# A change to a kernel

A Trainium2 kernel in Tile for eight cores. Each change is traced through the code before it is run; then its result is given, and at the end why.

## The inputs

From the reference program:

~~~python
D_MODEL = 1024
BATCH = 1
SEQ = 256
DEPTH = 2
N_A_LAYERS = DEPTH // 2
N_B_LAYERS = DEPTH - N_A_LAYERS
D_FF = 4 * D_MODEL
NORM_EPS = 1e-6
CHUNK = 128
SGU_WIDTH = D_MODEL
SGU_GROUPS = 8
SGU_GROUP_DIM = SGU_WIDTH // SGU_GROUPS
N_HEADS = 16
N_KV_HEADS = 4
HEADS_PER_GROUP = N_HEADS // N_KV_HEADS
HEAD_DIM = D_MODEL // N_HEADS
CMP_BLOCK = 32
CMP_STRIDE = 16
CMP_HIDDEN = 4 * HEAD_DIM
SEL_BLOCK = 64
N_SELECT = 16
WINDOW = 512
Q_BLOCK = 16
N_BRANCH = 3
FORCE_SCORE = 1e4
kernel_name = 'yoco_gmlp_nsa_hybrid'
_drawn_inputs = setup_float32
def setup_float32(seed: int = 0) -> dict:
    key = jax.random.key(0)
    ks = jax.random.split(key, 32)
    f32 = jnp.float32
    D = D_MODEL
    n = lambda k, shape, s: jax.random.normal(k, shape, f32) * s
    HD = N_HEADS * HEAD_DIM
    return {
        'x': n(ks[0], (BATCH, SEQ, D), 1.0),
        'c': n(ks[1], (BATCH, D), 1.0),
        'ada_w': n(ks[2], (DEPTH, D, 6 * D), D ** -0.5),
        'ada_b': n(ks[3], (DEPTH, 6 * D), 0.05),
        'norm_g': 1.0 + n(ks[4], (DEPTH, 4, D), 0.1),
        'a_w_in': n(ks[5], (N_A_LAYERS, D, 2 * SGU_WIDTH), D ** -0.5),
        'a_ln_g': 1.0 + n(ks[6], (N_A_LAYERS, SGU_WIDTH), 0.1),
        'a_ln_b': n(ks[7], (N_A_LAYERS, SGU_WIDTH), 0.05),
        'a_w_s': n(ks[8], (N_A_LAYERS, SGU_GROUPS, CHUNK, CHUNK), CHUNK ** -0.5),
        'a_b_s': 1.0 + n(ks[9], (N_A_LAYERS, SGU_GROUPS, CHUNK), 0.1),
        'a_w_out': n(ks[10], (N_A_LAYERS, SGU_WIDTH, D), SGU_WIDTH ** -0.5),
        'kv_ada_w': n(ks[11], (D, 2 * D), D ** -0.5),
        'kv_ada_b': n(ks[12], (2 * D,), 0.05),
        'kv_norm_g': 1.0 + n(ks[13], (D,), 0.1),
        'kv_w': n(ks[14], (D, 2 * N_BRANCH * N_KV_HEADS * HEAD_DIM), D ** -0.5),
        'cmp_pos': n(ks[15], (2, CMP_BLOCK, HEAD_DIM), 0.5),
        'cmp_w1': n(ks[16], (2, CMP_BLOCK * HEAD_DIM, CMP_HIDDEN), (CMP_BLOCK * HEAD_DIM) ** -0.5),
        'cmp_b1': n(ks[17], (2, CMP_HIDDEN), 0.05),
        'cmp_w2': n(ks[18], (2, CMP_HIDDEN, HEAD_DIM), CMP_HIDDEN ** -0.5),
        'cmp_b2': n(ks[19], (2, HEAD_DIM), 0.05),
        'b_w_in': n(ks[20], (N_B_LAYERS, D, HD + N_BRANCH * N_HEADS), D ** -0.5),
        'b_w_out': n(ks[21], (N_B_LAYERS, HD, D), HD ** -0.5),
        'ff_w_in': n(ks[22], (DEPTH, D, D_FF), D ** -0.5),
        'ff_w_out': n(ks[23], (DEPTH, D_FF, D), D_FF ** -0.5),
    }
def setup_float32(seed=0):
    import zlib
    import numpy as np
    out = dict(_drawn_inputs(seed))
    spreads = {}
    factors = {'a_ln_b': 3.981, 'cmp_b1': 6.759, 'cmp_b2': 3.673}
    for name, (base, spread) in spreads.items():
        noise = np.random.default_rng([zlib.crc32(name.encode()), seed]).standard_normal(out[name].shape)
        drawn = base * np.exp(spread * noise) if base else spread * noise
        out[name] = __import__('jax').numpy.asarray(drawn.astype(out[name].dtype))
    for name, factor in factors.items():
        out[name] = (out[name] * factor).astype(out[name].dtype)
    return out
def setup_inputs():
    return {k: jnp.asarray(v).astype(jnp.bfloat16) for k, v in setup_float32(0).items()}
~~~

## The kernel

This version passes the check below. Parts that the changes do not touch are left out, as marked.

~~~python
import math
from concourse import mybir
import concourse.bass as bass
AF = mybir.ActivationFunctionType
ALU = mybir.AluOpType
AX = mybir.AxisListType
BF = mybir.dt.bfloat16
F32 = mybir.dt.float32
GROUPS = [list(range(8))]
ALL = ("core_a", "core_b", "hbm")
EPS = 1e-6
NEG = -1e30
def input_shard_spec():
    return {
        "c": (None, ALL),
        "ada_w": (None, ALL, None),
        "kv_ada_w": (ALL, None),
        "a_ln_g": (None, ALL),
        "a_ln_b": (None, ALL),
        "a_w_s": (None, ALL, None, None),
        "a_b_s": (None, ALL, None),
        "a_w_out": (None, ALL, None),
# ... lines 23 to 31 left out
def kernel(tc, ins, outs):
    nc = tc.nc
    out = outs[0]
    V, S, G, T = nc.vector, nc.scalar, nc.gpsimd, nc.tensor
# ... lines 36 to 39 left out
    with tc.sbuf_pool(name="w", bufs=1) as wp, tc.sbuf_pool(name="a", bufs=1) as sp, \
# ... lines 41 to 43 left out
        def sb(name, shape, dt=BF):
            return sp.tile(shape, dt, name=name)
        def big(name, shape, dt=BF):
            return bp.tile(shape, dt, name=name)
        def acc(shape, dt=F32):
            return pa.tile(shape, dt, name="acc")
        def acc2(shape, dt=F32):
            return pb.tile(shape, dt, name="tp")
        def after(i, dep):
            if dep is not None:
                tc.add_manual_dep(i.ins, dep.ins.name, mybir.DependencyInfo(
                    mybir.DependencyClass.Sync, mybir.DependencyReason.DATA), reason="paced load")
        def dma(dst, src, dep=None, eng=None):
            after((eng or nc.sync).dma_start(out=dst, in_=src), dep)
        def wt(name, shape, dt=BF):
            return wp.tile(shape, dt, name=name)
        def coll(outs_, n):
            return tc.collective(replica_groups=GROUPS, shared_outs=outs_, sems=n)
# ... lines 62 to 66 left out
        xa = wt("xa", [128, 2, 1024])
        dma(xa[:, 0], ins["x"][0, 0:128, :])
        dma(xa[:, 1], ins["x"][0, 128:256, :])
        vrow = wt("vrow", [23, 1024])
        dma(vrow[0:8], ins["norm_g"].rearrange("l q d -> (l q) d"), eng=nc.scalar)
        dma(vrow[8:20], ins["ada_b"].rearrange("l (q d) -> (l q) d", d=1024), eng=nc.scalar)
        dma(vrow[20:22], ins["kv_ada_b"].rearrange("(q d) -> q d", d=1024), eng=nc.scalar)
        dma(vrow[22:23], ins["kv_norm_g"].rearrange("(o d) -> o d", o=1), eng=nc.scalar)
        awin = wt("awin", [128, 8, 256])
        awv = ins["a_w_in"][0].rearrange("(p c) f -> p c f", c=8)
        dma(awin[:, :, 128:256], awv[:, :, bass.ds(1024 + 128 * pid, 128)])
        ones = sb("ones", [128, 256])
        V.memset(ones[:], 1.0)
        zer = sb("zer", [128, 128])
        V.memset(zer[:], 0.0)
        ident = sb("ident", [128, 128])
        G.affine_select(out=ident[:], in_=ones[:, 0:128], pattern=[[-1, 128]], compare_op=ALU.is_equal, fill=0.0,
                        base=0, channel_multiplier=1)
        cmask = sb("cmask", [128, 128])
        G.affine_select(out=cmask[:], in_=zer[:], pattern=[[-1, 128]], compare_op=ALU.is_ge, fill=NEG,
                        base=0, channel_multiplier=1)
        xmask = sb("xmask", [128, 2, 16])
        for k in range(2):
            G.affine_select(out=xmask[:, k, :], in_=zer[:, 0:16], pattern=[[-16, 16]], compare_op=ALU.is_ge,
                            fill=NEG, base=128 * k - 31, channel_multiplier=1)
        V.memset(xmask[:, :, 15:16], -1e29)
        epst = sb("epst", [128, 1], F32)
        V.memset(epst[:], EPS)
        le8 = sb("le8", [128, 1], F32)
        V.memset(le8[:], math.log(8.0 * EPS))
        cT = sb("cT", [128, 16])
        V.memset(cT[:], 0.0)
        warm_ps = pw.tile([128, 512], F32, name="warm")
        def warm(n):
            for _ in range(n):
                T.matmul(warm_ps[:, 0:256], lhsT=ones[:, 0:128], rhs=ones[:], start=True, stop=True)
        ce = sb("ce", [128, 1], F32)
        S.activation(ce[:], c_sb[:], AF.Exp, scale=-1.0)
        V.tensor_scalar(out=ce[:], in0=ce[:], scalar1=1.0, scalar2=None, op0=ALU.add)
        V.reciprocal(out=ce[:], in_=ce[:])
        cact = sb("cact", [128, 1])
        V.tensor_tensor(out=cact[:], in0=ce[:], in1=c_sb[:], op=ALU.mult)
        def mods_mm(name, srcs):
            n = 8 * len(srcs)
            ps = acc2([128, n])
            for i, w in enumerate(srcs):
                for k in range(8):
                    T.matmul(ps[:, 8 * i + k:8 * i + k + 1], lhsT=w[:, k::8], rhs=cact[:], start=True, stop=True)
            part = sb(name + "p", [128, n], F32)
            ci = V.tensor_copy(out=part[:], in_=ps[:])
            ev = sb(name + "e", [128, 8, n], F32)
            return part, ev, ci
        def mods_sum(name, ev, n, biases):
            m = sb(name, [128, n], F32)
            V.tensor_reduce(out=m[:], in_=ev[:].rearrange("p r f -> p f r"), axis=AX.X, op=ALU.add)
            for lo, q0, nq in biases:
                V.tensor_tensor(out=m[:, lo:lo + 8 * nq].rearrange("p (q c) -> p q c", c=8),
                                in0=m[:, lo:lo + 8 * nq].rearrange("p (q c) -> p q c", c=8),
                                in1=vt[:, :, q0:q0 + nq].rearrange("p c q -> p q c"), op=ALU.add)
            return m
        def scale_of(name, sc, q):
            s = sb(name, [128, 8], F32)
            V.scalar_tensor_tensor(out=s[:], in0=sc, scalar=1.0, in1=vt[:, :, q], op0=ALU.add, op1=ALU.mult)
            return s
        def gate_of(name, gm, q):
            s = sb(name, [128, 8], F32)
            V.tensor_tensor(out=s[:], in0=gm, in1=vt[:, :, q], op=ALU.mult)
            return s
        def bcopy(name, src):
            s = sb(name, [128, 8])
            V.tensor_copy(out=s[:], in_=src)
            return s
        def ada(w, q):
            return w[:, 1024 * q:1024 * q + 1024]
# ... lines 141 to 143 left out
        V.tensor_copy(out=vsel2[:], in_=vsel[:, bass.ds((vpid // 2) * 2, 1), :].rearrange("p o f -> p (o f)"))
        warm(18)
        m0ap, m0ae, ci = mods_mm("m0a", [ada(ada0, 0), ada(ada0, 1)])
        with coll([m0ae[:]], 1) as cc:
# ... lines 148 to 154 left out
        lng = wt("lng", [128, 128])
        dma(lng[:], ins["a_ln_g"][:, :].broadcast_to([128, 128]))
        lnb = wt("lnb", [1, 128])
        dma(lnb[:], ins["a_ln_b"][:, :])
        bs = wt("bs", [1, 128])
        dma(bs[:], ins["a_b_s"][0])
        for q in range(2, 6):
            dma(ada0[:, 1024 * q:1024 * q + 1024], ins["ada_w"][0, :, 1024 * q:1024 * q + 1024], dep=ci)
        def rstd(dst, src, scale):
            S.activation(dst, src, AF.Ln, bias=epst[0:dst.shape[0], :], scale=scale)
            S.activation(dst, dst, AF.Exp, scale=-0.5)
        ssx = sb("ssx", [128, 2], F32)
        rx = sb("rx", [128, 2], F32)
# ... lines 168 to 170 left out
        S.activation(scr[:], xa[:, 0], AF.Square, accum_out=ssx[:, 0:1])
        V.scalar_tensor_tensor(out=scr2[:], in0=xa[:, 1], scalar=1.0, in1=xa[:, 1], op0=ALU.mult, op1=ALU.mult,
                               accum_out=ssx[:, 1:2])
        vt = sb("vt", [128, 8, 23])
        pvt = acc2([128, 8, 24], BF)
        for c in range(8):
            T.transpose(pvt[:, c, 0:23], vrow[:, c::8], ident[0:23, 0:23])
        V.tensor_copy(out=vt[:], in_=pvt[:, :, 0:23])
        for k in range(2):
            rstd(rx[:, k:k + 1], ssx[:, k:k + 1], 1.0 / 1024)
        S.preload_act_table_set("gelu_apprx_tanh_and_others")
        V.tensor_scalar(out=xn[:, 0], in0=xa[:, 0], scalar1=rx[:, 0:1], scalar2=None, op0=ALU.mult)
        m0a = mods_sum("m0a", m0ae, 16, [(0, 8, 2)])
        s_0 = scale_of("s_0", m0a[:, 8:16], 0)
        sh_0 = m0a[:, 0:8]
        V.tensor_scalar(out=xn[:, 1], in0=xa[:, 1], scalar1=rx[:, 1:2], scalar2=None, op0=ALU.mult)
        hT = sb("hT", [128, 8, 256])
        warm(15)
        for cp in range(4):
            tp = acc([128, 2, 256], BF)
            for k in range(2):
                for cc_ in range(2):
                    T.transpose(tp[:, cc_, 128 * k:128 * k + 128], xn[:, k, 2 * cp + cc_::8], ident[:])
            for cc_ in range(2):
                c = 2 * cp + cc_
                if cp == 2:
                    S.activation(hT[:, c], tp[:, cc_], AF.Identity, bias=sh_0[:, c:c + 1], scale=s_0[:, c:c + 1])
                else:
                    V.tensor_scalar(out=hT[:, c], in0=tp[:, cc_], scalar1=s_0[:, c:c + 1], scalar2=sh_0[:, c:c + 1],
                                    op0=ALU.mult, op1=ALU.add)
        pv = [acc([128, 128]) for _ in range(2)]
        pu = acc([128, 256])
# ... lines 203 to 227 left out
        def ff_loads(w1, w2, l):
            a = ins["ff_w_in"][l].rearrange("(p c) f -> p c f", c=8)
            b = ins["ff_w_out"][l].rearrange("(c p) f -> p c f", p=128)
            return ([(w1[:, 2 * i:2 * i + 2], a[:, 2 * i:2 * i + 2]) for i in range(4)],
                    [(w2[:, i], b[:, i]) for i in range(4)])
# ... lines 233 to 242 left out
        V.tensor_copy(out=wT[:], in_=tpw[:])
# ... lines 244 to 247 left out
        V.tensor_copy(out=x0[:], in_=tpx[:])
# ... lines 249 to 251 left out
        V.tensor_copy(out=rs[:], in_=prs[:])
# ... lines 253 to 262 left out
        def m0b_mm(qs_):
            for q in qs_:
                for k in range(8):
                    T.matmul(pmo[:, 8 * q + k:8 * q + k + 1], lhsT=ada(ada0, 2 + q)[:, k::8], rhs=cact[:],
                             start=True, stop=True)
# ... lines 268 to 286 left out
        def m0b_part():
            m0b_mm(range(2, 4))
            S.copy(out=m0bp[:], in_=pmo[:])
            return m0bp, m0be
        def m0b_fin():
            m0b = mods_sum("m0b", m0be, 32, [(0, 10, 4)])
            M0["sh2"] = bcopy("sh2_0", m0b[:, 8:16])
            M0["g1"] = gate_of("g1_0", m0b[:, 0:8], 1)
            M0["s2"] = scale_of("s2_0", m0b[:, 16:24], 2)
            M0["g2"] = gate_of("g2_0", m0b[:, 24:32], 3)
# ... lines 297 to 305 left out
            def mm(j, ks=range(n)):
                if j not in regs:
                    regs[j] = acc([128, 8, 32])
                for k in ks:
                    T.matmul(regs[j][:], lhsT=lhs[k][:, j::8], rhs=rhs[k], start=(k == 0), stop=(k == n - 1))
            def evac(j):
                d = yb[:, j // 2, :, j % 2, :]
                if j % 2 == 0:
                    info["v"] = V.tensor_copy(out=d, in_=regs[j][:])
                else:
                    info["last"] = S.copy(out=d, in_=regs[j][:])
                    incs.append(cc.remote_dma_broadcast_einops(
                        ye[:, j // 2], yb[:, j // 2].rearrange("p s j t -> p s (j t)"), remote_sem=cc.sems[j // 2],
                        rearrange="R p S f -> S p R f"))
# ... lines 320 to 347 left out
        def bc(t, h):
            return t[:, 4 * h:4 * h + 4].unsqueeze(2).broadcast_to([128, 4, 32])
        def resid(name, ys, gg_fn, xo, e4=None, mid=None, pe_mid=None, last=False):
            sq = sb(name + "sq", [128, 8, 32])
            for h in range(2):
# ... lines 353 to 383 left out
        def gather(name, gy, xs, xo, attn, fold, nwarm, part=None, pre=None):
# ... lines 385 to 396 left out
            if attn:
                for j in range(8):
                    incs[j // 2] += cc.remote_dma_broadcast_einops(xe[:, j], xs[:, j], remote_sem=cc.sems[j // 2],
                                                                   repeat="R p f -> S p R f")
            else:
                for q in range(4):
                    incs[q] = cc.remote_dma_broadcast_einops(
# ... lines 404 to 408 left out
            S.activation(sq[:], xs[:], AF.Square)
            p = acc2([128, 32])
            for j in range(8):
                T.matmul(p[:], lhsT=ones[:, 0:128], rhs=sq[:, j, :], start=(j == 0), stop=(j == 7))
            L = sb(name + "L", [128, 32], F32)
            Li = S.activation(L[:], p[:], AF.Ln, bias=epst[:], scale=1.0 / 1024)
            S.activation(rinv[:], L[:], AF.Exp, scale=0.5)
            e4 = None
            if attn:
                S.activation(r2[:], L[:], AF.Exp, scale=-0.5)
            inc = cc.remote_dma_broadcast_einops(rie[:], rinv[0:1, :], remote_sem=cc.sems[4], repeat="R p f -> S p R f")
            if attn:
                inc2 = cc.remote_dma_broadcast_einops(r2e[:], r2[:], remote_sem=cc.sems[5], repeat="R p f -> S p R f")
            for i in range(4):
                cc.wait_inc(cc.sems[i], incs[i], acquire=[xe[:, 2 * i:2 * i + 2] if attn else xe[:, i]])
            cc.wait_inc(cc.sems[4], inc, acquire=[rie[:]])
            if attn:
                cc.wait_inc(cc.sems[5], inc2, acquire=[r2e[:]])
            cm.__exit__(None, None, None)
            row = fold()
            warm(nwarm)
            if not attn:
                e4 = sb(name + "e4", [128, 32])
                S.activation(e4[:], L[:], AF.Exp, scale=2.0, bias=le8[:])
            xx = sb(name + "x", [128, 8, 32], F32)
            return xe, rie, r2e, e4, xx, row, Li
        def row_mm(w1, sh, js):
            for j in js:
                T.matmul(warm_ps[0:1, :], lhsT=sh[:, j:j + 1], rhs=w1[:, j], start=(j == 0), stop=(j == 7))
        def ff_fold(name, w1, s, sh):
            def f():
                w1s = wt("w1s", [128, 8, 512])
                row = sb(name + "row", [1, 512])
                for j in range(6):
                    V.tensor_scalar(out=w1s[:, j], in0=w1[:, j], scalar1=s[:, j:j + 1], scalar2=None, op0=ALU.mult)
                S.activation(w1s[:, 6], w1[:, 6], AF.Copy, scale=s[:, 6:7])
                S.copy(out=row[:], in_=warm_ps[0:1, :])
                S.activation(w1s[:, 7], w1[:, 7], AF.Copy, scale=s[:, 7:8])
                return w1s, row
            return f
        def ff(name, xe, rie, w1s, row, w2, nwarm, filler=None):
            mids = [acc([128, 256]) for _ in range(4)]
            def mm(b, j):
                T.matmul(mids[b][:], lhsT=w1s[:, j, 128 * b:128 * b + 128],
                         rhs=xe[:, j // 2, :, j % 2, :], start=(j == 0), stop=False)
            for j in range(4):
                for b in range(4):
                    mm(b, j)
            act = sb(name + "act", [128, 4, 256])
            rl = sb(name + "rl", [128, 4, 256])
            for b in range(4):
                for j in range(4, 8):
                    mm(b, j)
                T.matmul(mids[b][:], lhsT=row[:, 128 * b:128 * b + 128], rhs=rie[:].rearrange("p r t -> p (r t)"),
                         start=False, stop=True)
                S.activation(rl[:, b], mids[b][:], AF.Relu)
                V.tensor_tensor(out=act[:, b], in0=rl[:, b], in1=rl[:, b], op=ALU.mult)
            return rs_stage(name, [w2[:, b] for b in range(4)], [act[:, b] for b in range(4)], nwarm, filler=filler)
        def residx(xx, gy, xo):
            V.tensor_tensor(out=xx[:], in0=gy[:], in1=xo[:], op=ALU.add)
        ys, info = rs_stage("a", [awout], [gm[:]], 2, m0b_part, m0b_fin, part_ev=m0be)
        for d, s_ in l1a[2:4]:
# ... lines 471 to 479 left out
        for q in range(2):
            dma(kvada[:, 1024 * q:1024 * q + 1024], ins["kv_ada_w"][:, 1024 * q:1024 * q + 1024], dep=li)
        xe, rie, _, e4, x1, (w1s, row), _ = gather("A", gy, xs, x0, False, ff_fold("f0", w1a, M0["s2"], M0["sh2"]), 0)
        residx(x1, gy, x0)
        kvl = wt("kvl", [128, 8, 5, 64])
        kvv = ins["kv_w"].rearrange("(p c) f -> p c f", c=8)
        cols = [half * 256 + grp * 64, 512 + grp * 64, 1024 + grp * 64, 768 + grp * 64, 1280 + grp * 64]
        def kv_load(u, dep):
            dma(kvl[:, :, u, :], kvv[:, :, bass.ds(cols[u], 64)], dep=dep)
        bwv = ins["b_w_in"][0].rearrange("(p c) f -> p c f", c=8)
        ql = wt("ql", [128, 8, 134])
        for u in range(3):
            kv_load(u, li)
        pm1 = acc2([128, 32])
        m1ap = sb("m1ap", [128, 32], F32)
        def m1a_mm(q):
            w = (ada(ada1, 0), ada(ada1, 1), ada(kvada, 0), ada(kvada, 1))[q]
            for k in range(8):
                T.matmul(pm1[:, 8 * q + k:8 * q + k + 1], lhsT=w[:, k::8], rhs=cact[:], start=True, stop=True)
        def f0_fill(q):
            if q in (1, 2):
                m1a_mm(q - 1)
                warm(2)
        def m1a_rest():
            m1a_mm(2)
            m1a_mm(3)
            S.copy(out=m1ap[:], in_=pm1[:])
            warm(6)
        ys, info = ff("f0", xe, rie, w1s, row, w2a, 0, f0_fill)
        cw1 = wt("cw1", [128, 16, 256])
        cwv = ins["cmp_w1"][0].rearrange("(c p) f -> p c f", p=128)
        cw2 = wt("cw2", [128, 2, 64])
        cpos = wt("cpos", [32, 64])
        cb1 = wt("cb1", [128, 2])
        cb2 = wt("cb2", [128, 1])
        bwout = wt("bwout", [128, 1024])
        dma(ql[:, :, 0:128], bwv[:, :, bass.ds(128 * pid, 128)], dep=info["last"])
        dma(ql[:, :, 128:134], bwv[:, :, bass.ds(1024 + 6 * pid, 6)], dep=info["last"])
        dma(cpos[:], ins["cmp_pos"][0], dep=info["last"])
        for q in range(1):
            dma(cw1[:, 4 * q:4 * q + 4], cwv[:, 4 * q:4 * q + 4], dep=info["last"])
        kvw = wt("kvw", [128, 8, 384])
        qs = wt("qs", [128, 8, 134])
        M1 = {}
        def kvdup(u):
            for d in range(2):
                V.tensor_copy(out=kvw[:, :, 128 * u + 64 * d:128 * u + 64 * d + 64], in_=kvl[:, :, u, :])
        def m1a_mid(ev):
            m = mods_sum("m1a", ev, 32, [(0, 14, 2), (16, 20, 2)])
            M1["skv"] = scale_of("s_kv", m[:, 24:32], 22)
            M1["shkv"] = bcopy("sh_kv", m[:, 16:24])
            M1["s1"] = scale_of("s_1", m[:, 8:16], 4)
            M1["sh1"] = bcopy("sh_1", m[:, 0:8])
        for u in range(3):
            kvdup(u)
        gy, xs, li = resid("B", ys, lambda: M0["g2"], x1, e4=e4, pe_mid=m1a_rest)
        def l1_pre():
            krow = sb("krow", [1, 3, 2, 64])
            pr = acc2([1, 192])
            for j in range(8):
                T.matmul(pr[:], lhsT=M1["shkv"][:, j:j + 1], rhs=kvl[:, j, 0:3, :].rearrange("p u d -> p (u d)"),
                         start=(j == 0), stop=(j == 7))
            S.copy(out=krow[:], in_=pr[:].rearrange("o (u d) -> o u d", u=3).unsqueeze(2).broadcast_to([1, 3, 2, 64]))
            pp = acc2([64, 32], BF)
            T.transpose(pp[:], cpos[:], ident[0:32, 0:32])
            xb = sb("xb", [128, 16, 16])
            ppv = pp[:].rearrange("d (o two) -> d two o", two=2)
            S.copy(out=xb[0:64, :, 15], in_=ppv[:, 0, :])
            S.copy(out=xb[64:128, :, 15], in_=ppv[:, 1, :])
            for j in range(8):
                S.activation(qs[:, j], ql[:, j], AF.Copy, scale=M1["s1"][:, j:j + 1])
            return krow, xb
        xe, rie, r2e, _, x2, (krow, xb), Li = gather("B", gy, xs, x1, True, l1_pre, 0, m1ap, m1a_mid)
        for q in range(1, 4):
            dma(cw1[:, 4 * q:4 * q + 4], cwv[:, 4 * q:4 * q + 4], dep=Li)
# ... lines 555 to 564 left out
        l1b, l2b = ff_loads(w1b, w2b, 1)
        riv = rie[:].rearrange("p r t -> p (r t)")
        r2v = r2e[:].rearrange("p r t -> p (r t)")
        hk = sb("hT", [128, 8, 256])
        def xj(j):
            return xe[:, j].rearrange("p r t -> p (r t)")
        for j in range(8):
            V.tensor_scalar(out=hk[:, j], in0=xj(j), scalar1=M1["skv"][:, j:j + 1], scalar2=None, op0=ALU.mult)
        def proj(w, rhs, rw):
            ps = acc([128, 256])
            for j in range(8):
                T.matmul(ps[:], lhsT=w(j), rhs=rhs(j), start=(j == 0), stop=False)
            T.matmul(ps[:], lhsT=rw, rhs=riv, start=False, stop=True)
            return ps
        def kvp(u):
            return proj(lambda j: kvw[:, j, 128 * u:128 * u + 128], lambda j: hk[:, j],
                        krow[:, u].rearrange("o d f -> o (d f)"))
        qT = sb("qT", [128, 256])
        ks = sb("ks", [128, 256])
        kw = sb("kw", [128, 256])
        rc = sb("rc", [128, 2], F32)
        rcn = sb("rcn", [128, 2], F32)
        rscr = sb("rscr", [128, 128], F32)
        praw = kvp(0)
        for u in range(2):
            ps_ = slice(64 * u, 64 * u + 64)
            for z in range(2):
                def blk(a_):
                    return a_[ps_, 16 * z:16 * z + 240].rearrange("p (n e two) -> p e n two", two=2, e=8)[:, :, :, u]
                V.tensor_tensor(out=xb[ps_, 8 * z:8 * z + 8, 0:15], in0=blk(praw), in1=blk(r2v), op=ALU.mult)
        pr = acc2([1, 134])
        for j in range(8):
            T.matmul(pr[:], lhsT=M1["sh1"][:, j:j + 1], rhs=ql[:, j], start=(j == 0), stop=(j == 7))
        qrow = sb("qrow", [1, 134])
        S.copy(out=qrow[:], in_=pr[:])
        pks = kvp(1)
        phid = acc2([128, 2, 16])
        for hh in range(2):
            for o in range(16):
                T.matmul(phid[:, hh], lhsT=cw1[:, o, 128 * hh:128 * hh + 128], rhs=xb[:, o],
                         start=(o == 0), stop=(o == 15))
        for k in range(2):
            V.scalar_tensor_tensor(out=rscr[:], in0=r2v[:, 128 * k:128 * k + 128], scalar=1.0, in1=ident[:],
                                   op0=ALU.mult, op1=ALU.mult, accum_out=rc[:, k:k + 1])
        V.tensor_tensor(out=ks[:], in0=pks[:], in1=r2v, op=ALU.mult)
        V.tensor_scalar(out=rcn[:], in0=rc[:], scalar1=-1.0, scalar2=None, op0=ALU.mult)
        pq = proj(lambda j: qs[:, j, 0:128], xj, qrow[:, 0:128])
        hb = sb("hb", [128, 2], F32)
        V.tensor_tensor(out=hb[:], in0=phid[:, :, 15], in1=cb1[:], op=ALU.add)
        hz = sb("hz", [128, 2, 15], F32)
        V.tensor_tensor(out=hz[:], in0=phid[:, :, 0:15], in1=hb[:].unsqueeze(2).broadcast_to([128, 2, 15]), op=ALU.add)
        hq = sb("hq", [128, 2, 15], F32)
        V.tensor_tensor(out=hq[:], in0=hz[:], in1=hz[:], op=ALU.mult)
        V.tensor_scalar(out=hq[:], in0=hq[:], scalar1=0.044715 * 1.5957691216057308, scalar2=1.5957691216057308,
                        op0=ALU.mult, op1=ALU.add)
        V.tensor_tensor(out=hq[:], in0=hq[:], in1=hz[:], op=ALU.mult)
        S.activation(hq[:], hq[:], AF.Exp, scale=-1.0)
        V.scalar_tensor_tensor(out=qT[:], in0=pq[:], scalar=0.125, in1=r2v, op0=ALU.mult, op1=ALU.mult)
        pkw = kvp(2)
        V.tensor_scalar(out=hq[:], in0=hq[:], scalar1=1.0, scalar2=None, op0=ALU.add)
        V.reciprocal(out=hq[:], in_=hq[:])
        hid = sb("hid", [128, 2, 15])
        V.tensor_tensor(out=hid[:], in0=hq[:], in1=hz[:], op=ALU.mult)
        cw2d = wt("cw2d", [128, 2, 128])
        G.tensor_copy(out=cw2d[:, :, 0:64], in_=cw2[:])
        G.tensor_copy(out=cw2d[:, :, 64:128], in_=cw2[:])
        pc = acc2([128, 15])
        for hh in range(2):
            T.matmul(pc[:], lhsT=cw2d[:, hh], rhs=hid[:, hh], start=(hh == 0), stop=(hh == 1))
        V.tensor_tensor(out=kw[:], in0=pkw[:], in1=r2v, op=ALU.mult)
        V.tensor_scalar(out=cT[:, 0:15], in0=pc[:], scalar1=cb2[:], scalar2=None, op0=ALU.add)
        ce8 = sb("ce8", [128, 8, 16])
        cm = coll([ce8[:]], 1)
        cc = cm.__enter__()
        inc = cc.remote_dma_broadcast_einops(ce8[:], cT[:], remote_sem=cc.sems[0], repeat="R p f -> S p R f")
        cc.wait_inc(cc.sems[0], inc, acquire=[ce8[:]])
        cm.__exit__(None, None, None)
        vrow_ = sb("vrow_", [1, 128])
        pr = acc2([1, 128])
        for j in range(8):
            T.matmul(pr[:], lhsT=M1["shkv"][:, j:j + 1], rhs=kvl[:, j, 3:5, :].rearrange("p u d -> p (u d)"),
                     start=(j == 0), stop=(j == 7))
        S.copy(out=vrow_[:], in_=pr[:])
        pvv = acc([128, 2, 128])
        for k in range(2):
            for j in range(8):
                T.matmul(pvv[:, k], lhsT=hk[:, j, 128 * k:128 * k + 128],
                         rhs=kvl[:, j, 3:5, :].rearrange("p u d -> p (u d)"), start=(j == 0), stop=False)
            T.matmul(pvv[:, k], lhsT=riv[:, 128 * k:128 * k + 128], rhs=vrow_[:], start=False, stop=True)
        den = sb("den", [128, 2, 2, 3], F32)
        nmx = sb("nmx", [128, 2, 2, 3], F32)
        sg = sb("sg", [128, 2, 2, 3], F32)
        dg = sb("dg", [128, 2, 2, 3, 128])
        P = {}
        SC = {}
        PT = {}
        def score(k, h):
            nk = 128 * (k + 1)
            hp = slice(64 * h, 64 * h + 64)
            sc = acc([128, 2, nk])
            for b, kt in enumerate((ks, kw)):
                T.matmul(sc[:, b], lhsT=qT[hp, 128 * k:128 * k + 128], rhs=kt[hp, 0:nk], start=True, stop=False)
                T.matmul(sc[:, b, nk - 128:nk], lhsT=ident[:], rhs=cmask[:], start=False, stop=True)
            SC[k, h] = sc
        def smax(k, h):
            V.tensor_reduce(out=nmx[:, k, h, 1:3], in_=SC[k, h][:], axis=AX.X, op=ALU.max, negate=True)
        def sexp(k, h):
            p = sb(f"p{k}{h}", [128, 2, 128 * (k + 1)])
            for b in range(2):
                S.activation(p[:, b], SC[k, h][:, b], AF.Exp, bias=nmx[:, k, h, b + 1:b + 2],
                             accum_out=den[:, k, h, b + 1:b + 2])
            P[k, h] = p
        def gain(k):
            V.reciprocal(out=sg[:, k, :, 1:3], in_=den[:, k, :, 1:3])
            V.tensor_tensor(out=sg[:, k, :, 1:3], in0=sg[:, k, :, 1:3], in1=gtv[:, k, :, 1:3], op=ALU.mult)
        def diag(k, h):
            for b in (1, 2):
                V.tensor_scalar(out=dg[:, k, h, b], in0=ident[:], scalar1=sg[:, k, h, b:b + 1], scalar2=None,
                                op0=ALU.mult)
        def ptrans(k, h, eng):
            pt = acc([128, 2, k + 1, 128])
            for b in range(2):
                for kb in range(k + 1):
                    T.matmul(pt[:, b, kb], lhsT=P[k, h][:, b, 128 * kb:128 * kb + 128], rhs=dg[:, k, h, b + 1],
                             start=True, stop=True)
            t = sb(f"pt{k}{h}", [128, 2, k + 1, 128])
            if eng == 0:
                V.tensor_copy(out=t[:], in_=pt[:])
            else:
                S.copy(out=t[:], in_=pt[:])
            PT[k, h] = t
        score(0, 0)
        smax(0, 0)
        sexp(0, 0)
        score(0, 1)
        smax(0, 1)
        sexp(0, 1)
        score(1, 0)
        smax(1, 0)
        sexp(1, 0)
        score(1, 1)
        smax(1, 1)
        gt = sb("gt", [128, 2, 6], F32)
        gtv = gt[:].rearrange("p k (h b) -> p k h b", h=2)
        pg = acc2([128, 2, 6])
        for k in range(2):
            for j in range(8):
                T.matmul(pg[:, k], lhsT=xj(j)[:, 128 * k:128 * k + 128], rhs=qs[:, j, 128:134],
                         start=(j == 0), stop=False)
            T.matmul(pg[:, k], lhsT=riv[:, 128 * k:128 * k + 128], rhs=qrow[:, 128:134], start=False, stop=True)
        for k in range(2):
            S.activation(gt[:, k], pg[:, k], AF.Exp, scale=rcn[:, k:k + 1])
        sexp(1, 1)
        kc = sb("kc", [128, 16])
        vct = sb("vct", [64, 16])
        kci = V.tensor_copy(out=kc[:], in_=ce8[:, bass.ds((vpid // 2) * 2, 1), :].rearrange("p o f -> p (o f)"))
        V.tensor_copy(out=vct[:], in_=ce8[0:64, bass.ds((vpid // 2) * 2 + 1, 1), :].rearrange("p o f -> p (o f)"))
        V.tensor_scalar(out=gt[:], in0=gt[:], scalar1=1.0, scalar2=None, op0=ALU.add)
        V.reciprocal(out=gt[:], in_=gt[:])
        for q in range(3, 6):
            dma(a1[q][0], a1[q][1], dep=kci)
        for d, s_ in l1b[0:2]:
            dma(d, s_, dep=kci)
        scs = []
        for h in range(2):
            hp = slice(64 * h, 64 * h + 64)
            scc = acc2([128, 2, 16])
            for k in range(2):
                T.matmul(scc[:, k], lhsT=qT[hp, 128 * k:128 * k + 128], rhs=kc[hp, :], start=True, stop=False)
                T.matmul(scc[:, k], lhsT=ident[:], rhs=xmask[:, k], start=False, stop=True)
            scs.append(scc)
        pvc = acc2([16, 64], BF)
        T.transpose(pvc[:], vct[:], ident[0:64, 0:64])
        cs = sb("cs", [128, 2, 2, 16], F32)
        pcm = sb("pcm", [128, 2, 2, 16])
        gain(0)
        diag(0, 0)
        ptrans(0, 0, 1)
        diag(0, 1)
        ptrans(0, 1, 1)
        for h in range(2):
            V.tensor_reduce(out=nmx[:, h, :, 0], in_=scs[h][:], axis=AX.X, op=ALU.max, negate=True)
        for h in range(2):
            V.tensor_tensor(out=cs[:, h], in0=scs[h][:], in1=nmx[:, h, :, 0:1].broadcast_to([128, 2, 16]), op=ALU.add)
        S.activation(pcm[:], cs[:], AF.Exp)
        gain(1)
        diag(1, 0)
        ptrans(1, 0, 1)
        diag(1, 1)
        ptrans(1, 1, 1)
        V.tensor_reduce(out=den[:, :, :, 0], in_=pcm[:], axis=AX.X, op=ALU.add)
        V.reciprocal(out=sg[:, :, :, 0], in_=den[:, :, :, 0])
        V.tensor_tensor(out=sg[:, :, :, 0], in0=sg[:, :, :, 0], in1=gtv[:, :, :, 0].rearrange("p k h -> p h k"),
                        op=ALU.mult)
        for h in range(2):
            for k in range(2):
                V.tensor_scalar(out=dg[:, h, k, 0], in0=ident[:], scalar1=sg[:, h, k, 0:1], scalar2=None, op0=ALU.mult)
        vcm = sb("vcm", [16, 64])
        V.tensor_copy(out=vcm[:], in_=pvc[:])
        vv = sb("vv", [128, 2, 128])
        for k in range(2):
            V.tensor_scalar(out=vv[:, k], in0=pvv[:, k], scalar1=rc[:, k:k + 1], scalar2=None, op0=ALU.mult)
        ptcs = sb("ptcs", [16, 2, 2, 128])
        for k in range(2):
            ptc = acc2([16, 2, 128])
            for h in range(2):
                T.matmul(ptc[:, h], lhsT=pcm[:, h, k], rhs=dg[:, h, k, 0], start=True, stop=True)
            if k == 0:
                V.tensor_copy(out=ptcs[:, k], in_=ptc[:])
            else:
                S.copy(out=ptcs[:, k], in_=ptc[:])
        oT = sb("oT", [128, 256])
        for k in range(2):
            po = [acc([128, 128]) for _ in range(2)]
            for h in range(2):
                o = po[h][64 * h:64 * h + 64, :]
                first = True
                for b in range(2):
                    for kb in range(k + 1):
                        T.matmul(o, lhsT=vv[:, kb, 64 * b:64 * b + 64], rhs=PT[k, h][:, b, kb], start=first, stop=False)
                        first = False
                T.matmul(o, lhsT=vcm[:], rhs=ptcs[:, k, h], start=False, stop=True)
            V.tensor_copy(out=oT[0:64, 128 * k:128 * k + 128], in_=po[0][0:64, :])
            S.copy(out=oT[64:128, 128 * k:128 * k + 128], in_=po[1][64:128, :])
        m1be = sb("m1be", [128, 8, 32], F32)
        m1bp = sb("m1bp", [128, 32], F32)
        M1b = {}
        def m1b_part():
            pmo = acc2([128, 32])
            for q in range(4):
                for k in range(8):
                    T.matmul(pmo[:, 8 * q + k:8 * q + k + 1], lhsT=ada(ada1, 2 + q)[:, k::8], rhs=cact[:],
                             start=True, stop=True)
            S.copy(out=m1bp[:], in_=pmo[:])
            return m1bp, m1be
        def m1b_fin():
            m1b = mods_sum("m1b", m1be, 32, [(0, 16, 4)])
            M1b["g1"] = gate_of("g1_1", m1b[:, 0:8], 5)
            M1b["sh2"] = bcopy("sh2_1", m1b[:, 8:16])
            M1b["s2"] = scale_of("s2_1", m1b[:, 16:24], 6)
            M1b["g2"] = gate_of("g2_1", m1b[:, 24:32], 7)
# ... lines 806 to 809 left out
        gy, xs, li = resid("C", ys, lambda: M1b["g1"], x2, pe_mid=lambda: row_mm(w1b, M1b["sh2"], range(8)))
        xe, rie, _, e4, x3, (w1s, row), _ = gather("C", gy, xs, x2, False, ff_fold("f1", w1b, M1b["s2"], M1b["sh2"]), 0)
        residx(x3, gy, x2)
        ys, info = ff("f1", xe, rie, w1s, row, w2b, 6)
        xs, li = resid("D", ys, lambda: M1b["g2"], x3, e4=e4, last=True)
        pf = [acc2([32, 4, 128], BF) for _ in range(2)]
        for j in range(8):
            T.transpose(pf[j // 4][:, j % 4], xs[:, j, :], ident[:])
        fin = sb("fin", [32, 2, 64, 8])
        fe = sb("fe", [32, 2, 8, 512])
        fv = fin[:].rearrange("t h p j -> t j h p")
        with coll([fe[:]], 2) as cc:
            V.tensor_copy(out=fv[:, 0:4], in_=pf[0][:].rearrange("t j (h p) -> t j h p", h=2))
            S.copy(out=fv[:, 4:8], in_=pf[1][:].rearrange("t j (h p) -> t j h p", h=2))
            incs = [cc.remote_dma_broadcast_einops(fe[:, h], fin[:, h].rearrange("t p j -> t (p j)"),
                                                   remote_sem=cc.sems[h], repeat="R p f -> S p R f") for h in range(2)]
# ... lines 826 to 831 left out
~~~

## The check

Each version is built for the chip and then run in the instruction-level simulator with its race detector on. The run must end, and the outputs must be finite and agree with the reference within bounds. A version can fail by a data race, a semaphore race, a deadlock, NaN or inf, wrong values, a read of memory that it has not written, or a refusal by the build. The simulator fills memory that was never written with NaN and refuses most reads of bytes that still belong to an earlier tile. Tile gives a tile its slot at its first write; tiles of one tag take their slots in the order in which the code first writes them, while other ready work may be reordered; a deadlock over slots is found when the kernel is built.

## Change 1, to the kernel above

~~~diff
--- before.py
+++ after.py
@@ -85,6 +85,10 @@
         cmask = sb("cmask", [128, 128])
         G.affine_select(out=cmask[:], in_=zer[:], pattern=[[-1, 128]], compare_op=ALU.is_ge, fill=NEG,
                         base=0, channel_multiplier=1)
+        cmask2 = sb("cmask2", [128, 2, 256])
+        V.memset(cmask2[:], 0.0)
+        for b in range(2):
+            V.tensor_copy(out=cmask2[:, b, 128:256], in_=cmask[:])
         xmask = sb("xmask", [128, 2, 16])
         for k in range(2):
             G.affine_select(out=xmask[:, k, :], in_=zer[:, 0:16], pattern=[[-16, 16]], compare_op=ALU.is_ge,
@@ -504,7 +508,7 @@
             m1a_mm(2)
             m1a_mm(3)
             S.copy(out=m1ap[:], in_=pm1[:])
-            warm(6)
+            warm(11)
         ys, info = ff("f0", xe, rie, w1s, row, w2a, 0, f0_fill)
         cw1 = wt("cw1", [128, 16, 256])
         cwv = ins["cmp_w1"][0].rearrange("(c p) f -> p c f", p=128)
@@ -614,24 +618,23 @@
         hz = sb("hz", [128, 2, 15], F32)
         V.tensor_tensor(out=hz[:], in0=phid[:, :, 0:15], in1=hb[:].unsqueeze(2).broadcast_to([128, 2, 15]), op=ALU.add)
         hq = sb("hq", [128, 2, 15], F32)
-        V.tensor_tensor(out=hq[:], in0=hz[:], in1=hz[:], op=ALU.mult)
-        V.tensor_scalar(out=hq[:], in0=hq[:], scalar1=0.044715 * 1.5957691216057308, scalar2=1.5957691216057308,
-                        op0=ALU.mult, op1=ALU.add)
-        V.tensor_tensor(out=hq[:], in0=hq[:], in1=hz[:], op=ALU.mult)
+        V.scalar_tensor_tensor(out=hq[:], in0=hz[:], scalar=0.044715 * 1.5957691216057308, in1=hz[:],
+                               op0=ALU.mult, op1=ALU.mult)
+        V.scalar_tensor_tensor(out=hq[:], in0=hq[:], scalar=1.5957691216057308, in1=hz[:],
+                               op0=ALU.add, op1=ALU.mult)
         S.activation(hq[:], hq[:], AF.Exp, scale=-1.0)
-        V.scalar_tensor_tensor(out=qT[:], in0=pq[:], scalar=0.125, in1=r2v, op0=ALU.mult, op1=ALU.mult)
-        pkw = kvp(2)
         V.tensor_scalar(out=hq[:], in0=hq[:], scalar1=1.0, scalar2=None, op0=ALU.add)
         V.reciprocal(out=hq[:], in_=hq[:])
         hid = sb("hid", [128, 2, 15])
         V.tensor_tensor(out=hid[:], in0=hq[:], in1=hz[:], op=ALU.mult)
+        V.scalar_tensor_tensor(out=qT[:], in0=pq[:], scalar=0.125, in1=r2v, op0=ALU.mult, op1=ALU.mult)
+        pkw = kvp(2)
         cw2d = wt("cw2d", [128, 2, 128])
         G.tensor_copy(out=cw2d[:, :, 0:64], in_=cw2[:])
         G.tensor_copy(out=cw2d[:, :, 64:128], in_=cw2[:])
         pc = acc2([128, 15])
         for hh in range(2):
             T.matmul(pc[:], lhsT=cw2d[:, hh], rhs=hid[:, hh], start=(hh == 0), stop=(hh == 1))
-        V.tensor_tensor(out=kw[:], in0=pkw[:], in1=r2v, op=ALU.mult)
         V.tensor_scalar(out=cT[:, 0:15], in0=pc[:], scalar1=cb2[:], scalar2=None, op0=ALU.add)
         ce8 = sb("ce8", [128, 8, 16])
         cm = coll([ce8[:]], 1)
@@ -639,18 +642,17 @@
         inc = cc.remote_dma_broadcast_einops(ce8[:], cT[:], remote_sem=cc.sems[0], repeat="R p f -> S p R f")
         cc.wait_inc(cc.sems[0], inc, acquire=[ce8[:]])
         cm.__exit__(None, None, None)
-        vrow_ = sb("vrow_", [1, 128])
-        pr = acc2([1, 128])
-        for j in range(8):
-            T.matmul(pr[:], lhsT=M1["shkv"][:, j:j + 1], rhs=kvl[:, j, 3:5, :].rearrange("p u d -> p (u d)"),
-                     start=(j == 0), stop=(j == 7))
-        S.copy(out=vrow_[:], in_=pr[:])
-        pvv = acc([128, 2, 128])
+        gt = sb("gt", [128, 2, 6], F32)
+        gtv = gt[:].rearrange("p k (h b) -> p k h b", h=2)
+        pg = acc2([128, 2, 6])
         for k in range(2):
             for j in range(8):
-                T.matmul(pvv[:, k], lhsT=hk[:, j, 128 * k:128 * k + 128],
-                         rhs=kvl[:, j, 3:5, :].rearrange("p u d -> p (u d)"), start=(j == 0), stop=False)
-            T.matmul(pvv[:, k], lhsT=riv[:, 128 * k:128 * k + 128], rhs=vrow_[:], start=False, stop=True)
+                T.matmul(pg[:, k], lhsT=xj(j)[:, 128 * k:128 * k + 128], rhs=qs[:, j, 128:134],
+                         start=(j == 0), stop=False)
+            T.matmul(pg[:, k], lhsT=riv[:, 128 * k:128 * k + 128], rhs=qrow[:, 128:134], start=False, stop=True)
+        for k in range(2):
+            S.activation(gt[:, k], pg[:, k], AF.Exp, scale=rcn[:, k:k + 1])
+        V.tensor_tensor(out=kw[:], in0=pkw[:], in1=r2v, op=ALU.mult)
         den = sb("den", [128, 2, 2, 3], F32)
         nmx = sb("nmx", [128, 2, 2, 3], F32)
         sg = sb("sg", [128, 2, 2, 3], F32)
@@ -658,14 +660,15 @@
         P = {}
         SC = {}
         PT = {}
+        def prefill(k, h):
+            nk = 128 * (k + 1)
+            SC[k, h] = acc([128, 2, nk])
+            T.matmul(SC[k, h][:], lhsT=ident[:], rhs=cmask2[:, :, 256 - nk:256], start=True, stop=False)
         def score(k, h):
             nk = 128 * (k + 1)
             hp = slice(64 * h, 64 * h + 64)
-            sc = acc([128, 2, nk])
             for b, kt in enumerate((ks, kw)):
-                T.matmul(sc[:, b], lhsT=qT[hp, 128 * k:128 * k + 128], rhs=kt[hp, 0:nk], start=True, stop=False)
-                T.matmul(sc[:, b, nk - 128:nk], lhsT=ident[:], rhs=cmask[:], start=False, stop=True)
-            SC[k, h] = sc
+                T.matmul(SC[k, h][:, b], lhsT=qT[hp, 128 * k:128 * k + 128], rhs=kt[hp, 0:nk], start=False, stop=(b == 1))
         def smax(k, h):
             V.tensor_reduce(out=nmx[:, k, h, 1:3], in_=SC[k, h][:], axis=AX.X, op=ALU.max, negate=True)
         def sexp(k, h):
@@ -693,65 +696,66 @@
             else:
                 S.copy(out=t[:], in_=pt[:])
             PT[k, h] = t
+        pvv = acc([128, 2, 128])
+        prefill(0, 0)
+        prefill(0, 1)
         score(0, 0)
         smax(0, 0)
         sexp(0, 0)
         score(0, 1)
         smax(0, 1)
         sexp(0, 1)
+        prefill(1, 0)
+        prefill(1, 1)
         score(1, 0)
         smax(1, 0)
         sexp(1, 0)
         score(1, 1)
         smax(1, 1)
-        gt = sb("gt", [128, 2, 6], F32)
-        gtv = gt[:].rearrange("p k (h b) -> p k h b", h=2)
-        pg = acc2([128, 2, 6])
+        sexp(1, 1)
+        vrow_ = sb("vrow_", [1, 128])
+        pr = acc2([1, 128])
+        for j in range(8):
+            T.matmul(pr[:], lhsT=M1["shkv"][:, j:j + 1], rhs=kvl[:, j, 3:5, :].rearrange("p u d -> p (u d)"),
+                     start=(j == 0), stop=(j == 7))
+        V.tensor_copy(out=vrow_[:], in_=pr[:])
         for k in range(2):
             for j in range(8):
-                T.matmul(pg[:, k], lhsT=xj(j)[:, 128 * k:128 * k + 128], rhs=qs[:, j, 128:134],
-                         start=(j == 0), stop=False)
-            T.matmul(pg[:, k], lhsT=riv[:, 128 * k:128 * k + 128], rhs=qrow[:, 128:134], start=False, stop=True)
-        for k in range(2):
-            S.activation(gt[:, k], pg[:, k], AF.Exp, scale=rcn[:, k:k + 1])
-        sexp(1, 1)
+                T.matmul(pvv[:, k], lhsT=hk[:, j, 128 * k:128 * k + 128],
+                         rhs=kvl[:, j, 3:5, :].rearrange("p u d -> p (u d)"), start=(j == 0), stop=False)
+            T.matmul(pvv[:, k], lhsT=riv[:, 128 * k:128 * k + 128], rhs=vrow_[:], start=False, stop=True)
+        V.tensor_scalar(out=gt[:], in0=gt[:], scalar1=1.0, scalar2=None, op0=ALU.add)
+        V.reciprocal(out=gt[:], in_=gt[:])
+        gain(0)
+        diag(0, 0)
+        diag(0, 1)
         kc = sb("kc", [128, 16])
         vct = sb("vct", [64, 16])
         kci = V.tensor_copy(out=kc[:], in_=ce8[:, bass.ds((vpid // 2) * 2, 1), :].rearrange("p o f -> p (o f)"))
         V.tensor_copy(out=vct[:], in_=ce8[0:64, bass.ds((vpid // 2) * 2 + 1, 1), :].rearrange("p o f -> p (o f)"))
-        V.tensor_scalar(out=gt[:], in0=gt[:], scalar1=1.0, scalar2=None, op0=ALU.add)
-        V.reciprocal(out=gt[:], in_=gt[:])
         for q in range(3, 6):
             dma(a1[q][0], a1[q][1], dep=kci)
         for d, s_ in l1b[0:2]:
             dma(d, s_, dep=kci)
-        scs = []
+        scc = acc2([128, 2, 2, 16])
+        T.matmul(scc[:], lhsT=ident[:], rhs=xmask[:].unsqueeze(1).broadcast_to([128, 2, 2, 16]), start=True, stop=False)
         for h in range(2):
             hp = slice(64 * h, 64 * h + 64)
-            scc = acc2([128, 2, 16])
             for k in range(2):
-                T.matmul(scc[:, k], lhsT=qT[hp, 128 * k:128 * k + 128], rhs=kc[hp, :], start=True, stop=False)
-                T.matmul(scc[:, k], lhsT=ident[:], rhs=xmask[:, k], start=False, stop=True)
-            scs.append(scc)
+                T.matmul(scc[:, h, k], lhsT=qT[hp, 128 * k:128 * k + 128], rhs=kc[hp, :], start=False, stop=(h == 1 and k == 1))
+        cs = sb("cs", [128, 2, 2, 16], F32)
+        pcm = sb("pcm", [128, 2, 2, 16])
+        V.tensor_reduce(out=nmx[:, :, :, 0], in_=scc[:], axis=AX.X, op=ALU.max, negate=True)
+        V.tensor_tensor(out=cs[:], in0=scc[:], in1=nmx[:, :, :, 0:1].broadcast_to([128, 2, 2, 16]), op=ALU.add)
+        S.activation(pcm[:], cs[:], AF.Exp)
+        ptrans(0, 0, 1)
+        ptrans(0, 1, 1)
         pvc = acc2([16, 64], BF)
         T.transpose(pvc[:], vct[:], ident[0:64, 0:64])
-        cs = sb("cs", [128, 2, 2, 16], F32)
-        pcm = sb("pcm", [128, 2, 2, 16])
-        gain(0)
-        diag(0, 0)
-        ptrans(0, 0, 1)
-        diag(0, 1)
-        ptrans(0, 1, 1)
-        for h in range(2):
-            V.tensor_reduce(out=nmx[:, h, :, 0], in_=scs[h][:], axis=AX.X, op=ALU.max, negate=True)
-        for h in range(2):
-            V.tensor_tensor(out=cs[:, h], in0=scs[h][:], in1=nmx[:, h, :, 0:1].broadcast_to([128, 2, 16]), op=ALU.add)
-        S.activation(pcm[:], cs[:], AF.Exp)
         gain(1)
         diag(1, 0)
         ptrans(1, 0, 1)
         diag(1, 1)
-        ptrans(1, 1, 1)
         V.tensor_reduce(out=den[:, :, :, 0], in_=pcm[:], axis=AX.X, op=ALU.add)
         V.reciprocal(out=sg[:, :, :, 0], in_=den[:, :, :, 0])
         V.tensor_tensor(out=sg[:, :, :, 0], in0=sg[:, :, :, 0], in1=gtv[:, :, :, 0].rearrange("p k h -> p h k"),
@@ -764,15 +768,13 @@
         vv = sb("vv", [128, 2, 128])
         for k in range(2):
             V.tensor_scalar(out=vv[:, k], in0=pvv[:, k], scalar1=rc[:, k:k + 1], scalar2=None, op0=ALU.mult)
+        ptrans(1, 1, 1)
         ptcs = sb("ptcs", [16, 2, 2, 128])
         for k in range(2):
             ptc = acc2([16, 2, 128])
             for h in range(2):
                 T.matmul(ptc[:, h], lhsT=pcm[:, h, k], rhs=dg[:, h, k, 0], start=True, stop=True)
-            if k == 0:
-                V.tensor_copy(out=ptcs[:, k], in_=ptc[:])
-            else:
-                S.copy(out=ptcs[:, k], in_=ptc[:])
+            V.tensor_copy(out=ptcs[:, k], in_=ptc[:])
         oT = sb("oT", [128, 256])
         for k in range(2):
             po = [acc([128, 128]) for _ in range(2)]
~~~

### Trace

1. Hunks in diff order.
   - `cmask2`: new SBUF tile [128,2,256] bf16, 1 KiB per partition, written by a V memset and two V copies.
   - `warm(11)`: five more matmuls into `warm_ps`.
   - `hq` chain: four V operations become fewer through `scalar_tensor_tensor`; `qT` and `kvp(2)` move below `hid`.
   - `kw` multiply moves after the `ce8` collective; `gt`/`pg` move up; `vrow_`/`pvv` matmuls move down.
   - `prefill`/`score`: the mask becomes the first matmul of the group (tag `acc`); `score` matmuls have `start=False`.
   - Order of prefill, score, `sexp(1,1)`, `vrow_` (now a V copy), `pvv`, `gain(0)`, `diag`.
   - `scs` (two `tp` tiles) becomes one `scc` [128,2,2,16]; reduce, `cs` and `ptrans` are reordered.
   - `ptrans(1,1,1)` moves after `vv`; both `ptcs` copies go to V.

2. `cmask2`. The memset covers all 512 columns, then `cmask2[:, b, 128:256]` is overwritten from `cmask`, for b = 0 and 1. Tile tracks both the write-after-write and the read of `cmask`. For k=0, nk=128, the slice is 128:256, the causal mask twice. For k=1, nk=256, the slice is 0:256, zeros then the mask. This equals the old `sc[:, b, nk - 128:nk]` placement. Width is 2·256 = 512 fp32 at most, exactly one 2 KiB bank.

3. `hq`. Old: (hz·hz·c1 + c2)·hz. New: (hz·c1)·hz, then (hq + c2)·hz. The algebra is identical, and all inputs are SBUF tiles starting at partition 0.

4. Accumulation in `score`. The prefill has `start=True` and writes every column of its tile, so all bits of those columns are set. Then b=0 and b=1 arrive with `start=False` and add on 128 or 256 columns each. The Trainium skill's PSUM page says that a matmul without first_mm adds where the bit is set, and that last_mm has no effect. Is another group started in that bank before the scores? `prefill(0,1)` writes a different live tile, and two live tiles never share a bank. The sums are therefore qk + mask.

5. Slots of `acc`. `ff` keeps four `mids` open at once, so at least 4 slots exist. With 4, the first writes are praw, pks, pq, pkw, SC00, SC01, SC10, SC11, pvv, pt00, pt01, pt10, pt11, po. SC00 takes praw's slot (freed by the `xb` writes), SC01 pks's (freed by `ks`), SC10 pq's (freed by `qT`), SC11 pkw's (freed by `kw`). pvv takes SC00's after `sexp(0,0)`. pt00, pt01 and pt10 take the other SC slots. pt11 needs one more free slot: pt00's is freed by its `S.copy`, and pvv's by `vv`, which is now written before `ptrans(1, 1, 1)`. No cycle appears. `pvv = acc(...)` standing earlier claims nothing, because the slot comes at first write.

6. Slots of `tp`. Sequence: phid, pc, pg, pr, scc, pvc, ptc, ptc. pg is read by the two Exp activations, pr by `vrow_`, scc by the reduce and `cs`, pvc by `vcm` before the first ptc is written. Two slots suffice.

7. Moved reads. `pg` reads `qs`, `qrow`, `riv`; `gt`'s Exp reads `rcn`; all are written earlier. `gain(0)` reads `gtv` after `V.reciprocal(out=gt[:]...)` and `den` from `sexp(0, *)`. The score on `kw` follows its new multiply. `kc` is read by `scc` after its V copy. These are all tracked.

8. `scc` indices. `xmask[:].unsqueeze(1)` broadcast gives [h,k,16]; the scores go to `scc[:, h, k]`; `nmx[:, :, :, 0]`, `cs` and `pcm` keep [h,k]. The prefill sets bits on all 64 columns, so the four adds land correctly if executed one after another.

9. Do the four adds execute one after another? `lhsT=qT[hp, ...]` and `rhs=kc[hp, :]` have K = 64. For h=0, hp = 0:64, the row tile starting at row 0. For h=1, hp = 64:128, the row tile starting at row 64. Issue order: ident (K=128), (0,0), (0,1), (1,0), (1,1). The pair (0,1) then (1,0) uses disjoint row groups, with outputs `scc[:, 0, 1]` and `scc[:, 1, 0]`: columns 16–31 and 32–47 of the same bank, on all 128 partitions, hence the same quadrants.

10. What orders that pair? The Trainium skill's TensorE page says matmuls in distinct row groups run concurrently, with starts about 4 ns apart. Its PSUM page says different row tiles may not access one bank at the same time, that software must synchronise them, and that the collision is raised at 4 or more fp32 columns per matmul; here there are 16. Tile gives two TensorE instructions queue order only, which does not cover different row tiles. No semaphore or intervening instruction separates (0,1) from (1,0), and completion in program order does not keep their writes apart.

11. Was it so before? The old loop made `scc = acc2([128, 2, 16])` inside `for h`, so each row tile had its own bank, and `xmask` matmuls with K=128 lay between. `score` still has one h per tile: SC00 sees only rows 0–63, SC01 only rows 64–127. `prefill` with K=128 occupies all row groups, including those of the following score. `po[h]` is per h. In the printed code this hazard is thus confined to the merged `scc`.

12. Remaining places. `ptcs` copies by V read ptc after both matmuls. `vv` reads pvv after both k groups; k=1's `start=True` clears bits only, and k=0 is complete by then. The five extra warms touch only `warm_ps`, and `row_mm` for that layer comes later in PE order. Parts of gather, resid and rs_stage are left out; nothing here rests on them.

13. Weighing. Values, slots and operands close. The unclosed place is the pair of `scc` matmuls from row tiles 0 and 64 writing one PSUM bank with nothing between them. It exists on the written PE order itself. The uncertainty is whether the simulator models concurrency of row tiles; if it does not, the numbers are right and the version passes. The forecast is a PSUM bank conflict reported as a race.

Verdict before the run: it fails with a data race (chance of passing: 24 in 100).

### Result

The version failed with a data race.

~~~text
concourse.bass_interp.WorkerRaceCondition: Worker process crashed during simulation: 1 (exit code 1), 2 (exit code 1), 3 (exit code 1), 4 (exit code 1), 5 (exit code 1), 6 (exit code 1), 7 (exit code 1), 8 (exit code 1)
Worker 1 raised bass_rust.PsumBankConflict: PSUM bank conflict (core 0): PE WRITE(tp_1190) and the earlier PE WRITE(tp_1190) both use PSUM bank 6, partitions 0-31, and nothing orders them: the earlier instruction is PE instruction #1076 and engine PE is only synchronized with PE instructions through #1034. PSUM collision: two Tensor Engine matmuls from different row tiles (stationary operands at SBUF partitions 0 and 64, tiling mode 64x128) write the same PSUM bank quadrant (partitions 0-127 and 0-127) without ordering. The PE array runs different row tiles of one tiling mode concurrently; on  [cut]
Prior Instruction I-1193 :  PE Matmult out=[dt.float32@tp_1190_set+16:[[64, 128], [1, 16]]] in=[dt.bfloat16@kc_1181_set:[[16, 64], [1, 16]], dt.bfloat16@qT_961_set+128:[[256, 64], [1, 128]]] start_tensor_calc=False stop_tensor_calc=False tile_size=(64, 128) tile_position=(0, 0) ldweights=False  layer=timed_kernel
Current Instruction I-1194 :  PE Matmult out=[dt.float32@tp_1190_set+32:[[64, 128], [1, 16]]] in=[dt.bfloat16@kc_1181_set+1024:[[16, 64], [1, 16]], dt.bfloat16@qT_961_set+16384:[[256, 64], [1, 128]]] start_tensor_calc=False stop_tensor_calc=False tile_size=(64, 128) tile_position=(64, 0) ldweights=False  layer=timed_kernel
Prior Instruction Traceback:
File "kernel.py", line 745, in kernel
T.matmul(scc[:, h, k], lhsT=qT[hp, 128 * k:128 * k + 128], rhs=kc[hp, :], start=False, stop=(h == 1 and k == 1))
~~~

## Trying a fix

Steps 9 and 10 found it. I-1193 is `scc[:, 0, 1]` at offset 16 from row tile (0, 0); I-1194 is `scc[:, 1, 0]` at offset 32 from (64, 0). Both use bank 6; the current PE instruction is synchronized only through #1034, not #1076. One tile per `h` separates their banks.

~~~diff
--- before.py
+++ after.py
@@ -738,14 +738,17 @@
         for d, s_ in l1b[0:2]:
             dma(d, s_, dep=kci)
-        scc = acc2([128, 2, 2, 16])
-        T.matmul(scc[:], lhsT=ident[:], rhs=xmask[:].unsqueeze(1).broadcast_to([128, 2, 2, 16]), start=True, stop=False)
+        scs = [acc2([128, 2, 16]) for _ in range(2)]
+        for h in range(2):
+            T.matmul(scs[h][:], lhsT=ident[:], rhs=xmask[:], start=True, stop=False)
         for h in range(2):
             hp = slice(64 * h, 64 * h + 64)
             for k in range(2):
-                T.matmul(scc[:, h, k], lhsT=qT[hp, 128 * k:128 * k + 128], rhs=kc[hp, :], start=False, stop=(h == 1 and k == 1))
+                T.matmul(scs[h][:, k], lhsT=qT[hp, 128 * k:128 * k + 128], rhs=kc[hp, :], start=False, stop=(k == 1))
         cs = sb("cs", [128, 2, 2, 16], F32)
         pcm = sb("pcm", [128, 2, 2, 16])
-        V.tensor_reduce(out=nmx[:, :, :, 0], in_=scc[:], axis=AX.X, op=ALU.max, negate=True)
-        V.tensor_tensor(out=cs[:], in0=scc[:], in1=nmx[:, :, :, 0:1].broadcast_to([128, 2, 2, 16]), op=ALU.add)
+        for h in range(2):
+            V.tensor_reduce(out=nmx[:, h, :, 0], in_=scs[h][:], axis=AX.X, op=ALU.max, negate=True)
+        for h in range(2):
+            V.tensor_tensor(out=cs[:, h], in0=scs[h][:], in1=nmx[:, h, :, 0:1].broadcast_to([128, 2, 16]), op=ALU.add)
         S.activation(pcm[:], cs[:], AF.Exp)
         ptrans(0, 0, 1)
~~~

Each bank now receives one K=128 mask matmul and then scores from one row tile, the pattern `prefill` and `score` already use. The kernel before the change also held two `tp` score tiles; `pg` and `pr` are read before both slots are needed, and `pvc` follows the score reads in the code. No deadlock over slots follows. The remaining risk is a later fault that the stop hid, around `pvv` or the attention outputs; it appears small. Chance of passing: 88 in 100.

The patched version passed the check.

The run confirms that one `scs[h]` tile per row tile removes the reported conflict and that the check finds no further fault behind it; the patched version was not run on a chip. The patch cures the fault. It keeps the mask written first, now as two matmuls, and the single Exp; it gives up the single score tile and the merged reduce and `cs` add. The printed code shows no other place to mend.

## Why change 1 failed

The deciding rule stands in the PSUM page of the Trainium skill: different row tiles may not write one bank at the same time, and software must order them. Before the change, `scc = acc2([128, 2, 16])` inside `for h in range(2)` gave each row tile its own bank.

The fault is to be expected on the chip too: that page measures error 1004 at 4 or more fp32 columns per matmul.

The trace in hindsight. The forecast was right, and steps 9 and 10 decided it. Step 11 correctly finds the old per-h tiles.

Step 1's "four V operations become fewer" counts wrongly: three V operations become two.

Steps 5 and 6 rest on slot counts that are not printed: step 5 reads at least four from `mids` and traces the order "With 4", and step 6 says "Two slots suffice". The patched version built and passed, so no deadlock over slots arose there. The first result settles the doubt of step 13 over whether the simulator models row-tile concurrency.

To carry over. When a change merges PSUM tiles, check the SBUF start partitions of the matmul operands that write the merged tile: where they fall in different row tiles of one tiling mode and write the same PSUM bank quadrant with nothing ordering them, give each row tile its own bank or order the writes.
